# A change to a kernel

A Trainium2 kernel in raw Bass. Each change is traced through the code before it is run; then its result is given, and at the end why.

## The inputs

From the reference program:

~~~python
D_MODEL = 1024
BATCH = 1
SEQ = 256
DEPTH = 4
DEC_BATCH = 8
DEC_SEQ = 4
PAST_LEN = 2048
PAGE_SIZE = 128
N_MIXERS = 3
LAYER_MIXER = tuple(i % N_MIXERS for i in range(DEPTH))
N_GDN = LAYER_MIXER.count(0)
N_MLA = LAYER_MIXER.count(1)
N_MLSTM = LAYER_MIXER.count(2)
GDN_HEADS = D_MODEL // 128
GDN_DK = 128
GDN_DV = 128
GDN_CONV = 4
GDN_CHUNK = 64
GDN_QKV = GDN_HEADS * (2 * GDN_DK + GDN_DV)
GDN_Z = GDN_HEADS * GDN_DV
MLA_HEADS = D_MODEL // 128
MLA_NOPE = 128
MLA_ROPE = 64
MLA_V = 128
MLA_Q_RANK = 3 * D_MODEL // 8
MLA_KV_RANK = D_MODEL // 4
MLA_SCALE = (MLA_NOPE + MLA_ROPE) ** -0.5
ROPE_THETA = 10000.0
Q_BLOCK = 128
ML_HEADS = 4
ML_DK = D_MODEL // (2 * ML_HEADS)
ML_DV = D_MODEL // ML_HEADS
ML_CHUNK = 64
ML_QK = ML_HEADS * ML_DK
ML_V = ML_HEADS * ML_DV
D_FF = ((8 * D_MODEL // 3 + 127) // 128) * 128
EPS = 1e-6
kernel_name = 'hybrid_gdn_mla_mlstm_macaron_step'
~~~

The reference program's inputs, by name, type and shape:

~~~text
x_prompt: float32 [1, 256, 1024]
x_sample: float32 [8, 4, 1024]
state_gdn_S: float32 [2, 8, 8, 128, 128]
state_gdn_conv: float32 [2, 8, 3, 3072]
cache_mla_latent: float32 [1, 160, 128, 256]
cache_mla_rope: float32 [1, 160, 128, 64]
state_mlstm_C: float32 [1, 8, 4, 128, 256]
state_mlstm_n: float32 [1, 8, 4, 128]
state_mlstm_m: float32 [1, 8, 4]
page_table: int32 [8, 16]
norm_gains: float32 [4, 6, 1024]
w_ffn_up: float32 [4, 2, 1024, 5632]
w_ffn_down: float32 [4, 2, 2816, 1024]
gdn_w_in: float32 [2, 1024, 4112]
gdn_conv_w: float32 [2, 4, 3072]
gdn_a_log: float32 [2, 8]
gdn_dt_bias: float32 [2, 8]
gdn_norm_w: float32 [2, 128]
gdn_w_out: float32 [2, 1024, 1024]
mla_w_in: float32 [1, 1024, 704]
mla_q_norm: float32 [1, 384]
mla_kv_norm: float32 [1, 256]
mla_w_uq: float32 [1, 384, 1536]
mla_w_ukv: float32 [1, 256, 2048]
mla_w_out: float32 [1, 1024, 1024]
mlstm_w_in: float32 [1, 1024, 3080]
mlstm_i_bias: float32 [1, 4]
mlstm_f_bias: float32 [1, 4]
mlstm_w_out: float32 [1, 1024, 1024]
~~~

## The kernel

This version passes the check below. Parts that the changes do not touch are left out, as marked.

~~~python
from contextlib import ExitStack
import numpy as np
import concourse.bass as bass
from concourse import mybir
F32 = mybir.dt.float32
F32R = mybir.dt.float32r
I32 = mybir.dt.int32
ALU = mybir.AluOpType
ACT = mybir.ActivationFunctionType
AX = mybir.AxisListType
P = 128
D = 1024
KC = D // P
SEQ = 256
NB, NT = 8, 4
NS = NB * NT
T = SEQ + NS
# ... lines 18 to 23 left out
CH = 64
HG = 8
MH = 8
LH = 4
GQKV = 3 * HG * P
# ... lines 29 to 31 left out
QR, KVR, ROPE = 384, 256, 64
SCALE = (128 + 64) ** -0.5
LV = 6
NEG = -1e30
UNIT = 2048
NRAW = 4
NSPL = 2
def tables():
# ... lines 40 to 57 left out
    add = lambda keep: np.where(keep, 0.0, NEG).astype(np.float32)
    below = lambda l, r, c: (r // (2 << l) == c // (2 << l)) & (r >> l & 1 > 0) & (c >> l & 1 == 0)
    gdn = [("mask", np.concatenate([add(ck <= ci), add(ck < ci)], axis=1)),
# ... lines 61 to 70 left out
    gdn += [("pickcol", pickcol), ("seq", np.tile(seqcol, (4, 1))), ("keep", rows(~start_g)), ("eye", np.eye(HG, dtype=np.float32)),
# ... lines 72 to 76 left out
    half = ROPE // 2
# ... lines 78 to 85 left out
    mla = [("cos", np.concatenate([np.cos(ang)] * 2)), ("sin", np.concatenate([-np.sin(ang), np.sin(ang)])),
# ... lines 87 to 89 left out
    base = [("ident", np.eye(P, dtype=np.float32)), ("turn", np.eye(P, CH, dtype=np.float32)), ("ones", np.ones((P, P), np.float32))]
    return {"c_base": pack(base), "c_gdn": pack(gdn), "c_mla": pack(mla), "c_mlstm": pack(mls)}
# ... lines 92 to 102 stand in the diff
    ),
    "mla": dict(
# ... lines 105 to 124 left out
MIXERS = ("gdn", "mla", "mlstm")
DOWN_K = (6, 6, 5, 5)
NGAIN = DEPTH * 6 * KC
# ... lines 128 to 133 stand in the diff
        kind = MIXERS[MIXER[l]]
# ... lines 135 to 138 left out
def cols_units(w, k, start, stop, group=256):
    v = w.rearrange("(k p) n -> p k n", p=P)
    return [(v[:, 0:k, c:min(c + group, stop)], k, min(group, stop - c)) for c in range(start, stop, group)]
def units_of(sub, a):
    kind, l, n = sub
    if kind == "ffn":
# ... lines 145 to 155 left out
                k += nk
# ... lines 157 to 164 stand in the diff
        return (cols_units(w, KC, 0, QR + KVR + ROPE) + cols_units(a["mla_w_uq"][n], QR // P, 0, MH * 192, 384)
                + cols_units(a["mla_w_out"][n], KC, 0, D))
# ... lines 167 to 169 left out
def trunk(nc, a, subs):
# ... lines 171 to 176 left out
    for n, sub in enumerate(subs):
# ... lines 178 to 185 left out
    def sem(name):
        name = place[here[0]][name][0] if name in place.get(here[0], {}) else name
        if name not in sems:
            sems[name] = ctx.enter_context(nc.semaphore(name))
        return sems[name]
    def before(name):
        return place[here[0]][name][1] if name in place.get(here[0], {}) else 0
    def once(eng, name, v):
        eng.wait_ge(sem(name), v + before(name))
    with ctx:
        raw = [sb(f"raw{s}", [P, UNIT]) for s in range(NRAW)]
        split_at = nc.sbuf_base
        w_hi = [sb(f"w_hi{s}", [P, UNIT], F32R) for s in range(NSPL)]
# ... lines 199 to 201 left out
        xn_hi = sb("xn_hi", [P, KC, T], F32R)
        xn_lo = sb("xn_lo", [P, KC, T], F32R)
        base = sb("base", [P, 2 * P + CH])
        ident, swapped, ones = base[:, 0:P], base[:, CH:CH + P], base[:, P + CH:2 * P + CH]
        vec = sb("vec", [P, V_ALL])
        eps_t = sb("eps_t", [P, 4])
        rr = sb("rr", [P, 2, T])
        y = sb("y", [P, KC, T])
        sq_at = nc.sbuf_base
        sq = sb("sq", [P, KC, T])
        fbuf = sb("fbuf", [P, 2, 2, T])
        psum = ctx.enter_context(nc.psum_tensor("psum", [P, 8, 512], F32))
# ... lines 214 to 223 left out
        raw_in = [sem(f"raw_in{s}") for s in range(NRAW)]
        hi_ready, lo_ready, unit_used = sem("hi_ready"), sem("lo_ready"), sem("unit_used")
        ln_done = sem("ln_done")
        block = ctx.enter_context(nc.Block())
        units, ubase, uend = [], [], []
        for sub in subs:
# ... lines 230 to 235 left out
        def slot(u, i=0):
            return (u + sum(e + 2 <= u + (0 if isinstance(i, int) else 4) for e in entries)) % NSPL
# ... lines 238 to 245 left out
        def wview(buf, u):
            _, k, n = units[u]
            return buf[:, 0:k * n].rearrange("p (k n) -> p k n", k=k)
# ... lines 249 to 259 left out
        def sp_unit(sp, u):
            if u >= NRAW:
                sp.wait_ge(lo_ready, u - NRAW + 1)
            sp.dma_start(wview(raw[u % NRAW], u), units[u][0]).then_inc(raw_in[u % NRAW], 16)
        def act_split(act, u, i=0):
            if u >= NU:
                return
            act.wait_ge(raw_in[u % NRAW], 16 * i + 16 * (u // NRAW + 1))
            last_use = u - 2 if isinstance(i, int) and u - 2 in entries else u - NSPL + 1
# ... lines 269 to 274 stand in the diff
            dve.wait_ge(hi_ready, 4 * i + u + 1)
            dve.tensor_tensor(spread(w_lo[slot(u, i)], u), packed(raw[u % NRAW], u),
                              spread(w_hi[slot(u, i)], u).bitcast(F32), ALU.subtract).then_inc(lo_ready, 1)
        def pe_unit(pe, u, outs, hi, lo, start, stop, i=0, ready=None, late=0, leave=None):
            _, nk, n = units[u]
            pe.wait_ge(lo_ready, 4 * i + u + 1)
            wh, wl = wview(w_hi[slot(u, i)], u), wview(w_lo[slot(u, i)], u)
            for m, out in enumerate(outs):
                if late and m == 1:
                    pe.wait_ge(ln_done, late)
                c = slice(m * P, min((m + 1) * P, n))
                for k in range(nk):
                    if ready is not None and m == 0:
                        ready(k)
                    st, sp_ = start and k == 0, stop and k == nk - 1
                    pe.matmul(out, wh[:, k, c], hi(k), start=st, stop=False)
                    pe.matmul(out, wh[:, k, c], lo(k), start=False, stop=False)
                    last = pe.matmul(out, wl[:, k, c], hi(k), start=False, stop=sp_)
                if leave is not None and m == 0:
                    last.then_inc(half_used, 1)
                    pe_leave_part(pe, leave)
            last.then_inc(unit_used, 1)
# ... lines 297 to 310 left out
        y_copied, sq_ready, ss_done, r_ready = sem("y_copied"), sem("sq_ready"), sem("ss_done"), sem("r_ready")
        x_ready, xhi_ready, xlo_ready = sem("x_ready"), sem("xhi_ready"), sem("xlo_ready")
        H = KC // 2
        cuts = lambda n: KC if n < NSUB else H
        entered = lambda n: sum(cuts(m) for m in range(n))
        half_used = sem("half_used")
# ... lines 317 to 323 stand in the diff
            pool.tensor_tensor(sq_part, sq[:, 0:2, :], sq[:, 2:4, :], ALU.add).then_inc(sum_step, 1)
            for j, i in enumerate(chunks):
                pool.wait_ge(sq_ready, squares_before(q) + i + 1)
                pool.wait_ge(sum_step, done + j + 1)
                pool.tensor_tensor(sq_part, sq_part, sq[:, 2 * i:2 * i + 2, :], ALU.add).then_inc(sum_step, 1)
            pool.wait_ge(sum_step, done + len(chunks) + 1)
            pool.tensor_tensor(sq_total, sq_part[:, 0, :], sq_part[:, 1, :], ALU.add).then_inc(sq_sum, 1)
        def pe_filled(pe, u, bank, count):
            pe.wait_ge(hi_ready, u + 1)
            buf = w_hi[slot(u)]
            for _ in range(count):
# ... lines 335 to 345 stand in the diff
                pe.wait_ge(sq_ready, squares_before(2 * n + 1) + k - H + 2)
                last = pe.matmul(psum[:, 1, 0:T], ones, sq[:, k, :], start=False, stop=k == KC - 1)
            last.then_inc(ss_done, 1)
        def act_root(act, q):
            act.wait_ge(ss_done, q + 1)
            act.activation(rr[:, q % 2, :], psum[:, 1 if q % 2 else enter_bank(q // 2), 0:T], ACT.Ln, scale=1.0 / D,
                           bias=eps_t[:, 0:1]).then_inc(ln_done, 1)
            act.wait_ge(ln_done, q + 1)
            act.activation(rr[:, q % 2, :], rr[:, q % 2, :], ACT.Exp, scale=-0.5).then_inc(r_ready, 1)
        def act_square_x(act, n, i):
            q = 2 * n
            if q > 0:
                act.wait_ge(ss_done, q)
            act.activation(sq[:, 2 * i:2 * i + 2, :], x[:, 2 * i:2 * i + 2, :], ACT.Square).then_inc(sq_ready, 1)
        def act_enter(act, n):
# ... lines 361 to 363 left out
            for k in range(KC):
                act.wait_ge(x_ready, entered(n) + k + 1)
                act.activation(xn_hi[:, k, :], x[:, k, :], ACT.Copy, scale=gain(l, g, k)).then_inc(xhi_ready, 1)
                if k == 1:
# ... lines 368 to 377 stand in the diff
            dve.scalar_tensor_tensor(out=xn_lo[:, k, :], in0=x[:, k, :], scalar=gain(l, g, k),
                                     in1=xn_hi[:, k, :].bitcast(F32), op0=ALU.mult, op1=ALU.subtract).then_inc(xlo_ready, 1)
# ... lines 380 to 389 left out
        def xn(part):
            return lambda k: part[:, k, :]
# ... lines 392 to 397 left out
        def pe_enter(pe, n, outs):
# ... lines 399 to 402 left out
            for k in range(KC):
                pe.wait_ge(xhi_ready, entered(n) + k + 1)
                for g, out, c in outs:
                    hi, lo = weights[g]
                    pe.matmul(out, hi[:, k, c], xn_hi[:, k, :], start=k == 0, stop=False)
                    pe.matmul(out, lo[:, k, c], xn_hi[:, k, :], start=False, stop=False)
                pe.wait_ge(xlo_ready, entered(n) + k + 1)
                for i, (g, out, c) in enumerate(outs):
# ... lines 411 to 416 stand in the diff
                dve.wait_ge(sq_ready, squares_before(2 * n + 1) + i + 1 + (i == H - 1) * (k % 2))
                last = dve.tensor_scalar(y[:, k, :], psum[:, k, 0:T], gain(l, g, k), None, ALU.mult)
            last.then_inc(y_copied, 1)
        def act_square_y(act, n, i, u):
            if i == H - 1:
                act.wait_ge(half_used, n + 1)
                act.activation(sq[:, 2 * i, :], psum[:, 2 * i, 0:T], ACT.Square).then_inc(sq_ready, 1)
# ... lines 424 to 438 left out
        def pe_out(pe, n, u0, hi, lo, ready, first=0):
            for i in range(first, H):
                if subs[n][0] == "mlstm" and i == H - 1:
                    once(pe, "l_n_out", 1)
                pe_unit(pe, u0 + i, [psum[:, 2 * i, 0:T], psum[:, 2 * i + 1, 0:T]], hi, lo, True, True,
                        ready=ready if i == 0 else None, leave=n if i == H - 1 else None)
# ... lines 445 to 561 left out
        SP, PE, ACTE, DVE, POOL = {"ffn": sp_ffn}, {"ffn": pe_ffn}, {"ffn": act_ffn}, {"ffn": dve_ffn}, {}
# ... lines 563 to 573 left out
        if any(q[0] == "gdn" for q in subs):
# ... lines 575 to 587 left out
            CE, COLS = carve("g_ce", [P, 4, 18]), carve("g_cols", [P, 192])
# ... lines 589 to 638 left out
        rows8 = lambda r: y[0:HG, r, :]
        smp = lambda v: v[..., SEQ:T]
        tile = lambda p: slice(p * P, (p + 1) * P)
        chunk = lambda p, e: slice(p * P + e * CH, p * P + e * CH + CH)
        LNB, GG, GB, ED, SP_, AB, SSK, SSQ = 0, 1, 2, 3, 4, 6, 6, 7
        DBANK, KQBANK, ZBANK, XBANK, XTBANK = ((2, 3), (4, 5)), (6, 7), (2, 6), (4, 5), (3, 7)
        TBANK, UBANK, WBANK = (1, 1, 1, 1, 1, 1, 4, 5), ((2, 4), (3, 7)), ((5, 6), (0, 2))
        SUBANK, QSBANK, AYBANK, OBANK = (4, 5), (2, 6), (3, 7), (2, 6, 4, 5, 3, 7)
        halves = lambda e: slice(e * CH, (e + 1) * CH)
        quarter = lambda q: slice(q * NS, (q + 1) * NS)
        def sp_gdn(sp, n):
            gi, u0 = subs[n][2], ubase[n]
# ... lines 651 to 678 left out
            sp.dma_start(a["gdn_S_p"][gi, 0].rearrange("h d e -> d h e"), S[:]).then_inc(sem("g_sp_out"), 16)
# ... lines 680 to 682 left out
        def state_in(sp, gi, heads):
            for h in heads:
# ... lines 685 to 709 stand in the diff
                pool.memset(kqm[:], 0.0).then_inc(sem("g_zero"), 1)
                once(pool, "g_zero", 2 - g)
                for b in range(NB):
                    src = q4[:, 0:2, 4 * g:4 * g + 4, SEQ + NT * b:SEQ + NT * b + NT].rearrange("p a h t -> p h a t")
# ... lines 714 to 727 left out
            def added(k):
                g, half, hh = 1 - k // 8, k // 4 % 2, k % 4
# ... lines 730 to 744 left out
        def pe_gdn(pe, n):
            gi, u0 = subs[n][2], ubase[n]
            pe_enter(pe, n, [(0, psum[:, m, 0:T], tile(m)) for m in range(2)] + [(1, psum[0:32 + HG, 4, 0:T], slice(0, 32 + HG))])
            once(pe, "g_conv_in", 16)
            for k in range(3 * HG):
# ... lines 750 to 785 stand in the diff
            inverse_x(pe, 2)
# ... lines 787 to 830 left out
        def squares_summed(pe, j):
            if j == 0:
                once(pe, "g_hist", 1)
            once(pe, "g_sq", j + 5)
            for h in (2 * j, 2 * j + 1):
                for a_ in range(2):
                    last = pe.matmul(psum[32 * a_:32 * a_ + HG, 6 + a_, 0:T], gt("pickcol")[:, 7 - h:15 - h], SQ[:, a_, h, :],
                                     start=h == 0, stop=h == 7)
                    if h == 7:
                        last.then_inc(sem("g_ss"), 1)
        def gate_cols(pe):
# ... lines 842 to 845 left out
            for r, row in enumerate((SSQ, SSK, GG, LNB, ED)):
# ... lines 847 to 852 left out
                for q in range(4):
                    pe.matmul(psum[quarter(q), 4, 18 * r + 16:18 * r + 18], smp(rows8(row)), gt("pick")[:, 2 * q:2 * q + 2],
                              start=True, stop=True)
# ... lines 856 to 863 stand in the diff
            for k in range(KC):
                pe.matmul(out, wh[:, k, c], xn_hi[:, k, :], start=k == 0, stop=False)
                pe.matmul(out, wh[:, k, c], xn_lo[:, k, :], start=False, stop=False)
                last = pe.matmul(out, wl[:, k, c], xn_hi[:, k, :], start=False, stop=k == KC - 1)
            if t % 2 == 0:
                last.then_inc(sem("g_zt"), 1)
            else:
# ... lines 871 to 877 stand in the diff
                    once(pe, "g_trow_ready", q - 1)
                for k in range(4 * q, 4 * q + 4):
                    last = pe.transpose(psum[0:27, 2 + q % 2, (k % 4) * P:(k % 4 + 1) * P], tail[:, k, :], ident)
                last.then_inc(sem("g_tail_turned"), 1)
# ... lines 882 to 889 stand in the diff
                bank = psum[:, DBANK[g][k], :]
# ... lines 891 to 898 left out
            last.then_inc(sem("g_d"), 1)
# ... lines 900 to 910 left out
            last.then_inc(sem("g_kq"), 1)
        def turned(pe, t):
# ... lines 913 to 920 left out
            for hh in range(4):
                if g == 0:
                    last = pe.transpose(psum[:, TBANK[t], hh * P:(hh + 1) * P], q4[:, 1 + v, hh, tile(p)], ident)
                else:
                    for e in range(2):
                        last = pe.matmul(psum[halves(e), TBANK[t], hh * P:(hh + 1) * P], q4[:, 1 + v, 4 + hh, chunk(p, 1 - e)],
# ... lines 927 to 933 stand in the diff
            for g in range(2):
# ... lines 935 to 942 left out
            last.then_inc(sem("g_s1"), 1)
# ... lines 944 to 949 left out
            last.then_inc(sem("g_s1"), 1)
# ... lines 951 to 1002 left out
            last.then_inc(sem("g_s5"), 1)
# ... lines 1004 to 1087 left out
        def outputs_turned(pe, k):
# ... lines 1089 to 1096 left out
                for hh in range(4):
                    last = pe.transpose(psum[:, OBANK[k], hh * P:(hh + 1) * P], O[:, g, p, hh, :], (ident, swapped)[g])
# ... lines 1099 to 1134 stand in the diff
                    for p in range(2):
                        c = 8 * p + 4 * g + hh
# ... lines 1137 to 1139 left out
                last.then_inc(sem("g_dt"), 1)
# ... lines 1141 to 1143 left out
                               ).then_inc(sem("g_trow_ready"), 1)
# ... lines 1145 to 1147 left out
            def v_scaled(t):
                g, p = t // 4, t // 2 % 2
                once(act, "g_t", t + 1)
                for hh in range(4):
                    c = 8 * p + 4 * g + hh
                    last = act.activation(Vb[:, g, p, hh, :], psum[:, TBANK[t], hh * P:(hh + 1) * P], ACT.Copy,
# ... lines 1154 to 1163 stand in the diff
            act.activation(LK[:], COLS[:, 18:36], ACT.Ln, bias=eps_t[:, 0:1]).then_inc(sem("g_lk"), 1)
# ... lines 1165 to 1189 stand in the diff
                                      bias=BIAS[:, 16 + g:17 + g])
# ... lines 1191 to 1221 left out
            seq, cnt = sem("g_act_seq"), [1]
# ... lines 1223 to 1306 left out
        def act_gates(act, part):
            seq = sem("g_act_seq")
            if part == 0:
                once(act, "g_tab_in", 48)
                act.activation(gsm[:, 2:3], gsm[:, 1:2], ACT.Exp).then_inc(sem("g_alog"), 1)
                once(act, "g_abs", 1)
                act.activation(y[0:HG, AB:AB + 2, :], y[0:HG, AB:AB + 2, :], ACT.Exp, scale=-1.0).then_inc(seq, 1)
                act.wait_ge(seq, before("g_act_seq") + 1)
                act.activation(y[0:HG, AB:AB + 2, :], y[0:HG, AB:AB + 2, :], ACT.Ln, bias=ones[0:HG, 0:1]
                               ).then_inc(sem("g_lnp"), 1)
                return
            once(act, "g_gl", 1)
            act.activation(gsm[:, 4:16], gsm[:, 4:16], ACT.Exp).then_inc(sem("g_egl"), 1)
            act.preload_act_table_set("silu_and_others")
        def conv_silu(act, i):
            once(act, "g_conv", i + 1)
            act.activation(qkv[:, 2 * i:2 * i + 2, 0:SEQ], cacc[:, i % 2, :, 0:SEQ], ACT.Silu)
            for k in range(2):
                last = act.activation(smp(qkv[:, 2 * i + k, :]).rearrange("p (b t) -> p b t", b=NB),
                                      cacc[:, i % 2, k, 3 + SEQ:CW].rearrange("p (b t) -> p b t", b=NB)[:, :, 0:NT],
                                      ACT.Silu)
            last.then_inc(sem("g_silu"), 1)
            if i < 8:
                once(act, "g_silu", i + 1)
                act.activation(SQ[:, i // 4, i % 4 * 2:i % 4 * 2 + 2, :], qkv[:, 2 * i:2 * i + 2, :], ACT.Square
                               ).then_inc(sem("g_sq"), 1)
        def dve_gdn(dve, n):
            gi, u0 = subs[n][2], ubase[n]
            seq, cnt = sem("g_dve_seq"), [0]
            def step(ins):
# ... lines 1337 to 1342 stand in the diff
            once(dve, "g_tab_in", 48)
# ... lines 1344 to 1352 stand in the diff
            once(dve, "g_gate_read", 2)
            step(dve.tensor_scalar(rows8(SP_), rows8(SP_), gsm[:, 0:1], None, ALU.add))
# ... lines 1355 to 1401 stand in the diff
            col = lambda k: COLS[:, 18 * k:18 * k + 18]
            def decayed(g):
# ... lines 1404 to 1410 left out
                step(dve.tensor_tensor(B[g][:], gt("id2")[:, None, :].to_broadcast([P, 8, CH]),
# ... lines 1412 to 1417 stand in the diff
                    dve.tensor_tensor(R[g], psum[:, ZBANK[g], :].rearrange("q (n i) -> q n i", n=8),
# ... lines 1419 to 1423 left out
            def k_scaled(t):
                g, p = t // 4, t // 2 % 2
                once(dve, "g_t", t + 1)
                cols = slice(8 * p + 4 * g, 8 * p + 4 * g + 4)
                for k, dst in ((1, Kb), (2, KD)):
# ... lines 1429 to 1435 stand in the diff
            stt(out=CE[:, 0], in0=LK[:], scalar=0.5, in1=col(3), op0=ALU.mult, op1=ALU.add)
            dve.tensor_copy(CE[:, 3], col(2))
# ... lines 1438 to 1449 stand in the diff
            m2s = M2s[:].rearrange("q g a i -> q (g a i)")
# ... lines 1451 to 1484 left out
            def updated(k):
                g, half, hh = 1 - k // 8, k // 4 % 2, k % 4
# ... lines 1487 to 1564 left out
        def gates(dve, step):
# ... lines 1566 to 1575 left out
            dve.tensor_copy(gsm[:, 8:16, None], g4[:, :, NT - 1:NT]).then_inc(sem("g_gl"), 1)
# ... lines 1577 to 1579 left out
            dve.tensor_tensor(smp(rows8(ED)).rearrange("h (b t) -> h b t", b=NB),
                              g4[:, :, NT - 1:NT].to_broadcast([HG, NB, NT]), g4, ALU.subtract).then_inc(sem("g_rows"), 1)
        def hist(dve, i):
# ... lines 1583 to 1594 stand in the diff
            LC = 256
# ... lines 1596 to 1607 left out
            LCOL = carve("l_col", [P, 158])
# ... lines 1609 to 1619 left out
            LFT = [lf[:, 512 * k:512 * k + 512].rearrange("p (h i) -> p h i", h=4) for k in range(4)]
            LFS = [lf[:, 2048 + P * g:2048 + P * g + P].rearrange("p (h i) -> p h i", h=4) for g in range(2)]
# ... lines 1622 to 1631 left out
        NBANK, CBANK, LOBANK = ((2, 3, 4, 5), (4, 5, 2, 3)), (4, 5, 2, 3), (4, 2, 6, 5, 3, 6)
# ... lines 1633 to 1684 left out
        def pe_mlstm(pe, n):
# ... lines 1686 to 1689 left out
            for i in range(1, 8):
                if 2 <= i < 6:
                    once(pe, "l_kq", i - 1)
                elif i >= 6:
                    once(pe, "l_v", i - 5)
# ... lines 1695 to 1702 stand in the diff
                    for t, (cols, _, _) in enumerate(token_tiles):
# ... lines 1704 to 1991 left out
            def step(ins):
                cnt[0] += 1
                ins.then_inc(seq, 1)
                dve.wait_ge(seq, before("l_dve_seq") + cnt[0])
# ... lines 1996 to 2205 left out
        LSLOTS, RSLOTS = 4, 3
# ... lines 2207 to 2516 left out
            def step(ins):
                cnt[0] += 1
                ins.then_inc(seq, 1)
                act.wait_ge(seq, before("a_act_seq") + cnt[0])
# ... lines 2521 to 2621 left out
            def step(ins):
                cnt[0] += 1
                ins.then_inc(seq, 1)
                dve.wait_ge(seq, before("a_dve_seq") + cnt[0])
# ... lines 2626 to 2755 left out
        for src, r0, cnt in ((a["norm_gains"].rearrange("l n (k p) -> (l n k) p", p=P), V_GAIN, NGAIN),
                             (a["gdn_conv_w"].rearrange("g j (k p) -> (g j k) p", p=P), V_CONV, NCONV),
                             (a["gdn_norm_w"], V_GN, 2),
                             (a["mla_q_norm"].rearrange("g (k p) -> (g k) p", p=P), V_QN, QR // P),
                             (a["mla_kv_norm"].rearrange("g (k p) -> (g k) p", p=P), V_KVN, KVR // P)):
# ... lines 2761 to 2820 left out
        def _(dve):
# ... lines 2822 to 2839 left out
            for t, (cols, _, _) in enumerate(token_tiles):
                m = cols.stop - cols.start
                for half in range(2):
                    dve.wait_ge(sem("rows_turned"), 2 * t + half + 1)
                    dve.tensor_copy(xin(t)[0:m, 512 * half:512 * half + 512],
                                    psum[0:m, 2 * t + half + 2, :]).then_inc(out_rows, 1)
        @block.gpsimd
# ... lines 2847 to 2853 stand in the diff
INS = ["x_prompt", "x_sample", "state_gdn_S", "state_gdn_conv", "cache_mla_latent", "cache_mla_rope",
# ... lines 2855 to 2878 left out
~~~

## The check

Each version is built for the chip and then run in the instruction-level simulator with its race detector on. The run must end, and the outputs must be finite and agree with the reference within bounds. A version can fail by a data race, a semaphore race, a deadlock, NaN or inf, wrong values, a read of memory that it has not written, or a refusal by the build. The simulator fills memory that was never written with NaN and refuses most reads of bytes that still belong to an earlier tile. The race detector takes semaphore waits and drains, with what follows from them, as order. Queue order serves between TensorE's matmuls and transposes, except in the row-tile case below; on another engine it does not order a compute instruction's write after an earlier compute instruction's read, whatever the distance. It also counts as data races, when nothing orders them, two engines on one PSUM bank and 32-partition quadrant, reads included; two matmuls from different row tiles of one tiling mode into one bank and quadrant; and two Pool instructions in which different Q7 cores both read or both write the same 16 partitions, the cores being counted from each operand's start partition. A wait on an engine's compute instruction covers its earlier compute instructions. Most reads of SBUF or PSUM bytes last written under another tensor's name are refused, padding included.

## Change 1, to the kernel above

~~~diff
--- before.py
+++ after.py
@@ -92,11 +92,11 @@
 SIGNALS = {
     "gdn": dict(
         g_tab_in=48, g_conv_in=16, g_conv_out=32, g_s_in0=64, g_s_in1=64, g_s_out0=64, g_s_out1=64, g_sp_out=16,
-        g_hist_turned=1, g_tail_turned=6, g_ss=2, g_cols=1, g_zt=4, g_zs=4, g_d=2, g_kq=2, g_t=8, g_s1=2, g_s2=1, g_s3=1, g_s4=1, g_s5=2,
+        g_hist_turned=1, g_tail_turned=6, g_ss=2, g_cols=1, g_zt=2, g_zs=4, g_d=2, g_kq=2, g_t=8, g_s1=2, g_s2=1, g_s3=1, g_s4=1, g_s5=2,
         g_s6=1, g_s7=1, g_x_done=10, g_z_done=10, g_xt_done=10, g_u=4, g_w=4, g_ws=6, g_qs=4, g_su=8, g_ay=4, g_ot=6, g_ssu=16, g_ssu_copied=8, g_ay_copied=2,
-        g_evac=20, g_silu=12, g_sq=8, g_act_seq=4, g_lnp=1, g_alog=1, g_egl=1, g_lk=1, g_ce=1, g_trow_ready=6, g_dt=2,
+        g_evac=14, g_silu=12, g_sq=8, g_act_seq=4, g_lnp=1, g_alog=1, g_egl=1, g_lk=1, g_ce=1, g_trow_ready=6, g_dt=2,
         g_dts=1, g_tv=4, g_x=10, g_s_x=1, g_s_xt2=1, g_s_y=1, g_ue=4, g_qe=4, g_ms=5, g_ro=3, g_on=6, g_o_hi=6,
-        g_dve_seq=47, g_cbuf_normed=12, g_tail_normed=1, g_z_normed=4, g_hist=1, g_cbuf_half=2, g_cbuf_set=1, g_conv=12, g_tail=12, g_gate_read=2, g_abs=1, g_gl=1,
+        g_dve_seq=11, g_hist_in=10, g_tap=12, g_tapped=24, g_z_in=4, g_hist=1, g_cbuf_half=2, g_cbuf_set=1, g_conv=12, g_tail=12, g_gate_read=2, g_abs=1, g_gl=1,
         g_rows=1, g_egx=1, g_ssr=2, g_colc=1, g_tabr=1, g_e=1, g_m2=2, g_xt=12, g_tk=4, g_s_xt=1, g_s_kv=1, g_s_r=1, g_s_rhs=1,
         g_s_o=1, g_r=10, g_we=4, g_y=6, g_s=8, g_o=4, g_mq=3, g_f=6, g_o_split=6, g_s_new=8, g_s_odd=8,
         g_zero=2, g_kqm=2, g_s0d=8, g_ym=2, g_se=6,
@@ -128,6 +128,8 @@
 NCONV = 2 * 4 * (GQKV // P)
 V_GAIN, V_CONV, V_GN = 0, NGAIN, NGAIN + NCONV
 V_QN, V_KVN, V_ALL = V_GN + 2, V_GN + 2 + QR // P, V_GN + 2 + QR // P + KVR // P
+GDN_ORDER = (0, 1, 12, 2, 3, 4, 13, 5, 6, 7, 8, 9, 10, 11, 14, 15)
+GDN_TURNS = 14
 def sublayers():
     subs, seen = [], {}
     for l in range(DEPTH):
@@ -157,8 +159,8 @@
         return out
     if kind == "gdn":
         w = a["gdn_w_in"][n]
-        return (cols_units(w, KC, 0, 256) + cols_units(w, KC, GQKV + HG * P, GQKV + HG * P + 2 * HG)
-                + cols_units(w, KC, 256, GQKV + HG * P)
+        proj = cols_units(w, KC, 0, GQKV + HG * P)
+        return ([proj[0]] + cols_units(w, KC, GQKV + HG * P, GQKV + HG * P + 2 * HG) + [proj[i] for i in GDN_ORDER[1:]]
                 + cols_units(a["gdn_w_out"][n], KC, 0, D))
     if kind == "mla":
         w = a["mla_w_in"][n]
@@ -269,6 +271,14 @@
             if last_use > 0:
                 act.wait_ge(unit_used, 4 * i + last_use)
             act.activation(spread(w_hi[slot(u, i)], u), packed(raw[u % NRAW], u), ACT.Copy).then_inc(hi_ready, 1)
+        def act_split_half(act, u, part):
+            half = slice(H * part, H * part + H)
+            if part == 0:
+                act.wait_ge(raw_in[u % NRAW], 16 * (u // NRAW + 1))
+                act.wait_ge(unit_used, u - 2)
+            ins = act.activation(wview(w_hi[slot(u)], u)[:, half], wview(raw[u % NRAW], u)[:, half], ACT.Copy)
+            if part == 1:
+                ins.then_inc(hi_ready, 1)
         def dve_split(dve, u, i=0):
             if u >= NU:
                 return
@@ -317,7 +327,9 @@
         squares_before = lambda q: H * q + q // 2
         sq_sum, sum_step = sem("sq_sum"), sem("sum_step")
         sq_part, sq_total = fbuf[:, 0], fbuf[:, 1, 0, :]
-        steps_before = lambda q: 5 * (q // 2) + 3 * (q % 2)
+        pooled = lambda m: sum(s_[0] in ("ffn", "mla") for s_ in subs[:m])
+        summed = lambda q: (q + 1) // 2 + pooled(q // 2 + 1)
+        steps_before = lambda q: 2 * (q // 2) + 3 * pooled((q + 1) // 2)
         def pool_sums(pool, q):
             done, chunks = steps_before(q), range(2, H if q % 2 == 0 else H - 1)
             pool.wait_ge(sq_ready, squares_before(q) + (2 if q % 2 else H))
@@ -335,11 +347,17 @@
                 pe.matmul(psum[:, bank, 0:T], buf[:, 0:P], buf[:, 256:256 + T], start=True, stop=True)
         enter_bank = lambda n: 3 if subs[n][0] in ("ffn", "mla") else 5
         def pe_enter_sums(pe, n):
-            pe.wait_ge(sq_sum, 2 * n + 1)
+            pe.wait_ge(sq_sum, summed(2 * n))
             pe.matmul(psum[:, enter_bank(n), 0:T], ones, sq_total, start=True, stop=True).then_inc(ss_done, 1)
+        def pe_enter_pair(pe, n, i):
+            pe.wait_ge(sq_ready, squares_before(2 * n) + i + 1)
+            for k in (2 * i, 2 * i + 1):
+                last = pe.matmul(psum[:, enter_bank(n), 0:T], ones, sq[:, k, :], start=k == 0, stop=k == KC - 1)
+            if i == H - 1:
+                last.then_inc(ss_done, 1)
         def pe_leave_part(pe, n):
             pe.wait_ge(y_copied, H * n + 1)
-            pe.wait_ge(sq_sum, 2 * n + 2)
+            pe.wait_ge(sq_sum, summed(2 * n + 1))
             pe.matmul(psum[:, 1, 0:T], ones, sq_total, start=True, stop=False)
         def pe_leave_sums(pe, n):
             for k in range(2 * H - 2, 2 * H):
@@ -368,10 +386,10 @@
                     if n == 0:
                         act_second(act, 0)
                     act.activation(eps_t[:, 2:3], eps_t[:, 0:1], ACT.Copy).then_inc(hi_ready, 1)
-                if k % 2 == 1 and k < KC - 1:
+                if k % 2 == 1:
                     act_square_x(act, n, k // 2)
-            act_split(act, ubase[n] + 2)
-            act_square_x(act, n, H - 1)
+                elif k in (2, 4):
+                    act_split_half(act, ubase[n] + 2, k // 2 - 1)
         def dve_low_x(dve, n, k):
             l, g = subs[n][1], pre_gain(subs[n])
             dve.wait_ge(xhi_ready, entered(n) + k + 1)
@@ -411,6 +429,10 @@
                     last = pe.matmul(out, weights[g][0][:, k, c], xn_lo[:, k, :], start=False, stop=k == KC - 1)
                     if k == KC - 1 and (i + 1 == len(outs) or outs[i + 1][0] > g):
                         last.then_inc(unit_used, 1)
+                if subs[n][0] in ("gdn", "mlstm") and k in (4, 6, 7):
+                    pe_enter_pair(pe, n, (4, 6, 7).index(k))
+            if subs[n][0] in ("gdn", "mlstm"):
+                pe_enter_pair(pe, n, H - 1)
         def dve_take_y(dve, n, i):
             l, g = subs[n][1], post_gain(subs[n])
             for k in (2 * i, 2 * i + 1):
@@ -685,25 +707,6 @@
                 sp.dma_start(S0[h], a["state_gdn_S"][gi, :, h].rearrange("b d e -> d b e")).then_inc(sem(f"g_s_in{h // 4}"), 16)
         def pool_gdn(pool, n):
             u0 = ubase[n]
-            by_token = lambda v: v.rearrange("p k (b t) -> p k b t", b=NB)
-            pool.wait_ge(r_ready, 2 * n + 1)
-            once(pool, "g_cbuf_set", 1)
-            rp, rs = rr[:, 0:1, 0:SEQ], by_token(smp(rr[:, 0:1, :]))
-            for i in range(12):
-                once(pool, "g_evac", i + 1)
-                v = cbuf[:, i % 2, :, 3:3 + SEQ]
-                pool.tensor_tensor(v, v, rp.to_broadcast([P, 2, SEQ]), ALU.mult)
-                v = by_token(cbuf[:, i % 2, :, 3 + SEQ:CW])[:, :, :, 3:7]
-                pool.tensor_tensor(v, v, rs.to_broadcast([P, 2, NB, NT]), ALU.mult).then_inc(sem("g_cbuf_normed"), 1)
-            once(pool, "g_tail", 12)
-            v = tail[:, :, 0:3]
-            pool.tensor_tensor(v, v, rp[:, :, SEQ - 3:SEQ].to_broadcast([P, 3 * HG, 3]), ALU.mult)
-            v = by_token(tail[:, :, 3:27])
-            pool.tensor_tensor(v, v, rs[:, :, :, 1:4].to_broadcast([P, 3 * HG, NB, 3]), ALU.mult).then_inc(sem("g_tail_normed"), 1)
-            for j in range(4):
-                once(pool, "g_evac", 14 + 2 * j)
-                v = gz[:, 2 * j:2 * j + 2, :]
-                pool.tensor_tensor(v, v, rr[:, 0:1, :].to_broadcast([P, 2, T]), ALU.mult).then_inc(sem("g_z_normed"), 1)
             pool.wait_ge(unit_used, u0 + 17)
             for g in (1, 0):
                 kqm = KQM[g][slot(u0 + 16)]
@@ -750,36 +753,30 @@
                 last = pe.transpose(psum[:, 6 + k // 12, (k % 12) * 24:(k % 12) * 24 + 24],
                                     crow[:, k * P:(k + 1) * P], ident[0:24, 0:24])
             last.then_inc(sem("g_hist_turned"), 1)
-            for i in range(12):
-                if i >= 2:
-                    once(pe, "g_evac", i - 1)
-                    once(pe, "g_tail", i - 1)
-                if i > 0:
-                    pe_unit(pe, u0 + 1 + i, [psum[:, 2 * (i % 2), 0:T], psum[:, 2 * (i % 2) + 1, 0:T]], xn(xn_hi), xn(xn_lo),
-                            True, True, ready=(lambda k: pe_enter_sums(pe, n) if k == 6 else None) if i == 1 else None)
-                if 6 <= i < 10:
-                    squares_summed(pe, i - 6)
-                elif i == 10:
+            for t in range(1, GDN_TURNS):
+                if t >= 2:
+                    once(pe, "g_evac", t - 1)
+                b = 2 * (t % 2)
+                pe_unit(pe, u0 + 1 + t, [psum[:, b, 0:T], psum[:, b + 1, 0:T]], xn(xn_hi), xn(xn_lo), True, True)
+                if t in (7, 9, 10, 11):
+                    squares_summed(pe, (7, 9, 10, 11).index(t))
+                elif t == 12:
                     gate_cols(pe)
-            z_tile(pe, n, 0)
+            z_tile(pe, n, 4)
             decays(pe, 0)
             products(pe, 0)
-            z_tile(pe, n, 1)
             decays(pe, 1)
-            z_tile(pe, n, 2)
-            z_tile(pe, n, 3)
+            z_tile(pe, n, 5)
             tails_turned(pe, 0)
             products(pe, 1)
             tails_turned(pe, 1)
             inverse_first(pe, 0)
-            z_tile(pe, n, 4)
+            z_tile(pe, n, 6)
             tails_turned(pe, 2)
             inverse_first(pe, 1)
-            z_tile(pe, n, 5)
             inverse_z(pe, 1)
-            z_tile(pe, n, 6)
+            z_tile(pe, n, 7)
             inverse_x(pe, 1)
-            z_tile(pe, n, 7)
             sample_pairs(pe)
             inverse_z(pe, 2)
             sample_small(pe, 0)
@@ -856,8 +853,10 @@
             pe.matmul(psum[:, 4, 90:186], ones[0:HG, :], gsm[:, 16:112], start=True, stop=True).then_inc(sem("g_cols"), 1)
         def z_tile(pe, n, t):
             u = ubase[n] + 13 + t // 2
-            once(pe, "g_evac", 11 if t < 2 else 11 + t)
-            once(pe, "g_tail", 11)
+            if t < 6:
+                once(pe, "g_evac", GDN_TURNS - 1)
+            else:
+                once(pe, "g_z_in", t - 5)
             pe.wait_ge(lo_ready, u + 1)
             wh, wl = wview(w_hi[slot(u)], u), wview(w_lo[slot(u)], u)
             out, c = psum[:, t % 2, 0:T], tile(t % 2)
@@ -871,7 +870,7 @@
                 last.then_inc(unit_used, 1)
         def tails_turned(pe, r):
             if r == 0:
-                once(pe, "g_tail_normed", 1)
+                once(pe, "g_tail", 12)
                 once(pe, "g_dt", 1)
             for q in (2 * r, 2 * r + 1):
                 if q >= 2:
@@ -882,8 +881,7 @@
         def decays(pe, g):
             if g == 0:
                 once(pe, "g_tabr", 1)
-                once(pe, "g_evac", 12)
-                once(pe, "g_tail", 12)
+                once(pe, "g_evac", GDN_TURNS)
             else:
                 once(pe, "g_colc", 1)
             for k in range(2):
@@ -927,7 +925,7 @@
                                          ident, start=True, stop=True)
             last.then_inc(sem("g_t"), 1)
         def sample_pairs(pe):
-            once(pe, "g_evac", 20)
+            once(pe, "g_z_in", 4)
             once(pe, "g_silu", 12)
             pe.matmul(psum[:, 0, 0:P].rearrange("q (n i) -> q n i", n=2), ident_r[:],
                       smask_r[:, None, :].to_broadcast([P, 2, 2 * NS]), start=True, stop=False)
@@ -1099,36 +1097,38 @@
             last.then_inc(sem("g_ot"), 1)
         def act_gdn(act, n):
             gi, u0 = subs[n][2], ubase[n]
-            for i in range(12):
-                if i not in (0, 2):
-                    act_split(act, u0 + i + 2)
-                if i == 1:
-                    act_root(act, 2 * n)
-                    act_gates(act, 0)
-                    act_split(act, u0 + 4)
-                act.wait_ge(unit_used, u0 + i + 2)
-                b = 2 * (i % 2)
-                src = psum[:, b:b + 2, :]
-                by_token = lambda v: v.rearrange("p k (b t) -> p k b t", b=NB)
+            by_token = lambda v: v.rearrange("p k (b t) -> p k b t", b=NB)
+            def first_tap(i):
+                slot_, r = i % 2, V_CONV + gi * 4 * 3 * HG + 2 * i
                 if i >= 2:
                     once(act, "g_conv", i - 1)
-                    act.activation(by_token(cbuf[:, i % 2, :, 3 + SEQ:CW])[:, :, :, 0:3], by_token(chist[:, 2 * i:2 * i + 2, :]), ACT.Copy)
-                act.activation(cbuf[:, i % 2, :, 3:3 + SEQ], src[:, :, 0:SEQ], ACT.Copy)
-                act.activation(by_token(cbuf[:, i % 2, :, 3 + SEQ:CW])[:, :, :, 3:7], by_token(src[:, :, SEQ:T]), ACT.Copy
-                               ).then_inc(sem("g_evac"), 1)
-                act.activation(tail[:, 2 * i:2 * i + 2, 0:3], src[:, :, SEQ - 3:SEQ], ACT.Copy)
-                act.activation(by_token(tail[:, 2 * i:2 * i + 2, 3:27]), by_token(src[:, :, SEQ:T])[:, :, :, 1:4], ACT.Copy
-                               ).then_inc(sem("g_tail"), 1)
-                if i == 1:
+                    act.activation(by_token(cbuf[:, slot_, :, 3 + SEQ:CW])[:, :, :, 0:3], by_token(chist[:, 2 * i:2 * i + 2, :]),
+                                   ACT.Copy).then_inc(sem("g_hist_in"), 1)
+                    once(act, "g_hist_in", i - 1)
+                    once(act, "g_silu", i - 1)
+                else:
+                    once(act, "g_cbuf_set", 1)
+                once(act, "g_evac", GDN_ORDER.index(i) + 1)
+                for k in range(2):
+                    last = act.activation(cacc[:, slot_, k, 0:CW - 3], cbuf[:, slot_, k, 0:CW - 3], ACT.Copy,
+                                          scale=vec[:, r + k:r + k + 1])
+                last.then_inc(sem("g_tap"), 1)
+                act.activation(tail[:, 2 * i:2 * i + 2, 0:3], cbuf[:, slot_, :, SEQ:SEQ + 3], ACT.Copy)
+                act.activation(by_token(tail[:, 2 * i:2 * i + 2, 3:27]), by_token(cbuf[:, slot_, :, 3 + SEQ:CW])[:, :, :, 4:7],
+                               ACT.Copy).then_inc(sem("g_tail"), 1)
+            act_split(act, u0 + 3)
+            act_root(act, 2 * n)
+            first_tap(0)
+            act_gates(act, 0)
+            for t in range(1, GDN_TURNS):
+                i = GDN_ORDER[t]
+                act_split(act, u0 + 3 + t)
+                if i < 12:
+                    first_tap(i)
+                if t == 1:
                     act_gates(act, 1)
-                if i >= 1:
-                    conv_silu(act, i - 1)
-            def z_copy(t):
-                if t % 2 == 0:
-                    once(act, "g_zt", t // 2 + 1)
-                else:
-                    act.wait_ge(unit_used, u0 + 14 + t // 2)
-                act.activation(gz[:, t, :], psum[:, t % 2, 0:T], ACT.Copy).then_inc(sem("g_evac"), 1)
+                if GDN_ORDER[t - 1] < 12:
+                    conv_silu(act, GDN_ORDER[t - 1])
             def decay(g):
                 once(act, "g_d", g + 1)
                 for hh in range(4):
@@ -1154,10 +1154,11 @@
                                           scale=CE[:, 0, c:c + 1])
                 last.then_inc(sem("g_tv"), 1)
             def z_silu(j):
-                once(act, "g_z_normed", j + 1)
+                if j < 2:
+                    once(act, "g_evac", GDN_TURNS)
+                else:
+                    once(act, "g_z_in", 2 * j - 2)
                 act.activation(gz[:, 2 * j:2 * j + 2, :], gz[:, 2 * j:2 * j + 2, :], ACT.Silu).then_inc(sem("g_zs"), 1)
-            act_split(act, u0 + 14)
-            z_copy(0)
             conv_silu(act, 11)
             act.preload_act_table_set("natural_log_exp_and_others")
             once(act, "g_colc", 1)
@@ -1165,25 +1166,16 @@
             once(act, "g_e", 1)
             act.activation(CE[:], CE[:], ACT.Exp).then_inc(sem("g_ce"), 1)
             decay(0)
-            z_copy(1)
-            act_split(act, u0 + 15)
             decay(1)
-            z_copy(2)
-            z_copy(3)
-            act_split(act, u0 + 16)
+            act_split(act, u0 + 17)
             for q in range(4):
                 tail_rows(q)
             x_copy(0, 0)
-            z_copy(4)
             tail_rows(4)
             tail_rows(5)
             x_copy(0, 1)
-            z_copy(5)
-            act_split(act, u0 + 17)
-            z_copy(6)
             x_copy(1, 0)
             x_copy(1, 1)
-            z_copy(7)
             once(act, "g_s1", 1)
             for g in range(2):
                 last = act.activation(M2s[:, g].rearrange("q a i -> q (a i)"), psum[:, 0, 64 * g:64 * g + 64], ACT.Exp,
@@ -1337,6 +1329,37 @@
                 cnt[0] += 1
                 ins.then_inc(seq, 1)
                 dve.wait_ge(seq, before("g_dve_seq") + cnt[0])
+            by_token = lambda v: v.rearrange("p k (b t) -> p k b t", b=NB)
+            stt = dve.scalar_tensor_tensor
+            def evacuated(t):
+                i, b = GDN_ORDER[t], 2 * (t % 2)
+                dve.wait_ge(unit_used, u0 + 2 + t)
+                if i < 12:
+                    if i >= 2:
+                        once(dve, "g_tail", i - 1)
+                        once(dve, "g_conv", i - 1)
+                    dve.tensor_tensor(cbuf[:, i % 2, :, 3:3 + SEQ], psum[:, b:b + 2, 0:SEQ],
+                                      rr[:, 0:1, 0:SEQ].to_broadcast([P, 2, SEQ]), ALU.mult)
+                    last = dve.tensor_tensor(by_token(cbuf[:, i % 2, :, 3 + SEQ:CW])[:, :, :, 3:7],
+                                             by_token(psum[:, b:b + 2, SEQ:T]),
+                                             by_token(rr[:, 0:1, SEQ:T]).to_broadcast([P, 2, NB, NT]), ALU.mult)
+                else:
+                    j = i - 12
+                    last = dve.tensor_tensor(gz[:, 2 * j:2 * j + 2, :], psum[:, b:b + 2, 0:T],
+                                             rr[:, 0:1, :].to_broadcast([P, 2, T]), ALU.mult)
+                last.then_inc(sem("g_evac"), 1)
+            def tap(i, j):
+                if j == 1:
+                    once(dve, "g_tap", i + 1)
+                for k in range(2):
+                    r = V_CONV + (gi * 4 + j) * 3 * HG + 2 * i + k
+                    dst = cacc[:, i % 2, k, 0:CW - 3]
+                    last = stt(out=dst, in0=cbuf[:, i % 2, k, j:j + CW - 3], scalar=vec[:, r:r + 1], in1=dst, op0=ALU.mult, op1=ALU.add)
+                last.then_inc(sem("g_conv" if j == 3 else "g_tapped"), 1)
+            def last_taps(i):
+                for j in (2, 3):
+                    once(dve, "g_tapped", 2 * i + j - 1)
+                    tap(i, j)
             dve_split(dve, u0 + 2)
             for s in range(2):
                 last = dve.memset(cbuf[:, s, :, 0:3], 0.0)
@@ -1344,9 +1367,15 @@
             dve.tensor_copy(ident_r[:], ident)
             dve.tensor_copy(mask_r[:], gt("mask"))
             dve.tensor_copy(smask_r[:], gt("smask")).then_inc(sem("g_tabr"), 1)
+            once(dve, "g_hist_turned", 1)
+            step(dve.tensor_copy(chist.rearrange("p (a k) t -> p a (k t)", a=2), psum[:, 6:8, 0:288]))
+            dve.tensor_copy(chist[:, 0, 0:1], chist[:, 0, 0:1]).then_inc(sem("g_hist"), 1)
+            once(dve, "g_hist", 1)
+            for i in range(2):
+                hist(dve, i)
             dve_split(dve, u0 + 3)
-            dve.wait_ge(unit_used, u0 + 2)
             dve.wait_ge(r_ready, 2 * n + 1)
+            evacuated(0)
             dve.scalar_tensor_tensor(out=rows8(SP_ + 1), in0=psum[0:HG, 4, 0:T], scalar=-1.0, in1=rr[0:HG, 0, :],
                                      op0=ALU.mult, op1=ALU.mult).then_inc(sem("g_gate_read"), 1)
             dve.tensor_tensor(rows8(SP_), psum[32:32 + HG, 4, 0:T], rr[32:32 + HG, 0, :], ALU.mult).then_inc(sem("g_gate_read"), 1)
@@ -1355,47 +1384,29 @@
             both = y[0:HG, SP_:SP_ + 2, :]
             dve.scalar_tensor_tensor(out=y[0:HG, AB:AB + 2, :], in0=both, scalar=-1.0, in1=both, op0=ALU.mult, op1=ALU.max
                                      ).then_inc(sem("g_abs"), 1)
-            once(dve, "g_hist_turned", 1)
-            step(dve.tensor_copy(chist.rearrange("p (a k) t -> p a (k t)", a=2), psum[:, 6:8, 0:288]))
-            dve.tensor_copy(chist[:, 0, 0:1], chist[:, 0, 0:1]).then_inc(sem("g_hist"), 1)
-            once(dve, "g_hist", 1)
-            for s in range(2):
-                hist(dve, s)
-            for i in range(12):
-                if 2 < i < 11:
-                    dve_split(dve, u0 + i + 2)
-                if i == 0:
-                    dve_split(dve, u0 + 4)
+            tap(0, 1)
+            for t in range(1, GDN_TURNS):
+                i, was = GDN_ORDER[t], GDN_ORDER[t - 1]
+                evacuated(t)
+                if t == 12:
+                    for q, row in enumerate((SSQ, SSK)):
+                        once(dve, "g_ss", q + 1)
+                        dve.tensor_copy(rows8(row), psum[32 * q:32 * q + HG, 6 + q, 0:T]).then_inc(sem("g_ssr"), 1)
+                if was < 12:
+                    last_taps(was)
+                dve_split(dve, u0 + 3 + t)
+                if t == 1:
                     gates(dve, step)
-                elif i == 2:
+                elif t == 2:
                     once(dve, "g_egl", 1)
                     dve.tensor_tensor(gsm[:, 16:112].rearrange("h (c k) -> h c k", c=12),
                                       gsm[:, 4:16, None].to_broadcast([HG, 12, HG]),
                                       gt("eye")[:, None, :].to_broadcast([HG, 12, HG]), ALU.mult).then_inc(sem("g_egx"), 1)
-                elif i == 10:
-                    for t, row in enumerate((SSQ, SSK)):
-                        once(dve, "g_ss", t + 1)
-                        dve.tensor_copy(rows8(row), psum[32 * t:32 * t + HG, 6 + t, 0:T]).then_inc(sem("g_ssr"), 1)
-                elif i == 11:
-                    once(dve, "g_cols", 1)
-                    dve.tensor_copy(COLS[:, 0:186], psum[:, 4, 0:186]).then_inc(sem("g_colc"), 1)
-                    dve_split(dve, u0 + 13)
-                once(dve, "g_cbuf_normed", i + 1)
-                if i >= 2:
-                    once(dve, "g_silu", i - 1)
-                for j in range(4):
-                    for k in range(2):
-                        r = V_CONV + (gi * 4 + j) * 3 * HG + 2 * i + k
-                        src, dst = cbuf[:, i % 2, k, j:j + CW - 3], cacc[:, i % 2, k, 0:CW - 3]
-                        if j == 0:
-                            last = dve.tensor_scalar(dst, src, vec[:, r:r + 1], None, ALU.mult)
-                        else:
-                            last = dve.scalar_tensor_tensor(out=dst, in0=src, scalar=vec[:, r:r + 1], in1=dst,
-                                                            op0=ALU.mult, op1=ALU.add)
-                    if j < 3:
-                        step(last)
-                last.then_inc(sem("g_conv"), 1)
-            stt = dve.scalar_tensor_tensor
+                if i < 12:
+                    tap(i, 1)
+            once(dve, "g_cols", 1)
+            dve.tensor_copy(COLS[:, 0:186], psum[:, 4, 0:186]).then_inc(sem("g_colc"), 1)
+            last_taps(11)
             four = lambda v: v.rearrange("q (h e) -> q h e", h=4)
             two = lambda v: v.rearrange("q (g e) -> q g e", g=2)
             sc = lambda k: CE[:, k, 16:18, None].to_broadcast([P, 2, P])
@@ -1412,6 +1423,12 @@
                                        M2[g][:, :, :, 1, :].rearrange("q h p i -> q (h p) i"), ALU.subtract))
                 dve.tensor_tensor(XT[g][:], B[g][:], gt("first")[:, None, :].to_broadcast([P, 8, CH]), ALU.mult
                                   ).then_inc(sem("g_xt"), 1)
+            def z_evacuated(t):
+                if t % 2 == 0:
+                    once(dve, "g_zt", t // 2 - 1)
+                else:
+                    dve.wait_ge(unit_used, u0 + 14 + t // 2)
+                dve.tensor_tensor(gz[:, t, :], psum[:, t % 2, 0:T], rr[:, 0, :], ALU.mult).then_inc(sem("g_z_in"), 1)
             def masked_z(l):
                 for g in range(2):
                     once(dve, "g_z_done", 2 * (l - 1) + g + 1)
@@ -1429,7 +1446,6 @@
                     last = dve.tensor_tensor(dst[:, g, p], four(psum[:, TBANK[t], :]),
                                              CE[:, k, cols, None].to_broadcast([P, 4, P]), ALU.mult)
                 last.then_inc(sem("g_tk"), 1)
-            dve_split(dve, u0 + 14)
             once(dve, "g_colc", 1)
             once(dve, "g_lk", 1)
             stt(out=BIAS[:], in0=col(2), scalar=-1.0, in1=LK[:], op0=ALU.mult, op1=ALU.subtract)
@@ -1438,12 +1454,14 @@
             dve.tensor_tensor(CE[:, 2], col(4), LK[:], ALU.subtract)
             dve.tensor_tensor(CE[:, 1], col(3), col(2), ALU.add).then_inc(sem("g_e"), 1)
             dve.tensor_scalar(QE[:], col(0), EPS * P, EPS * EPS * P, ALU.mult, ALU.add)
+            z_evacuated(4)
             decayed(0)
-            dve_split(dve, u0 + 15)
+            z_evacuated(5)
             decayed(1)
-            dve_split(dve, u0 + 16)
+            dve_split(dve, u0 + 17)
+            z_evacuated(6)
             masked_z(1)
-            dve_split(dve, u0 + 17)
+            z_evacuated(7)
             xt_copy(1)
             once(dve, "g_s1", 1)
             once(dve, "g_dts", 1)
@@ -1583,12 +1601,10 @@
             for k in range(2):
                 last = dve.tensor_copy(cbuf[:, i % 2, k, 3 + SEQ:CW].rearrange("p (b t) -> p b t", b=NB)[:, :, 0:3],
                                        chist[:, 2 * i + k, :].rearrange("p (b t) -> p b t", b=NB))
-            if i < 2:
-                last.then_inc(sem("g_cbuf_half"), 1)
-                if i == 1:
-                    once(dve, "g_cbuf_half", 2)
-                    dve.memset(cbuf[:, 1, 1, 0:3], 0.0).then_inc(sem("g_cbuf_set"), 1)
-            return last
+            last.then_inc(sem("g_cbuf_half"), 1)
+            if i == 1:
+                once(dve, "g_cbuf_half", 2)
+                dve.memset(cbuf[:, 1, 1, 0:3], 0.0).then_inc(sem("g_cbuf_set"), 1)
         SP["gdn"], PE["gdn"], ACTE["gdn"], DVE["gdn"], POOL["gdn"] = sp_gdn, pe_gdn, act_gdn, dve_gdn, pool_gdn
         if any(q[0] == "mlstm" for q in subs):
             w[0] = 0
@@ -1695,8 +1711,7 @@
                     once(pe, "l_vs", i - 5)
                 u, b = u0 + 1 + i, 2 * (i % 2)
                 if i < 4:
-                    pe_unit(pe, u, [psum[:, b, 0:T], psum[:, b + 1, 0:T]], xn(xn_hi), xn(xn_lo), True, True,
-                            ready=(lambda k: pe_enter_sums(pe, n) if k == 6 else None) if i == 1 else None)
+                    pe_unit(pe, u, [psum[:, b, 0:T], psum[:, b + 1, 0:T]], xn(xn_hi), xn(xn_lo), True, True)
                 else:
                     pe.wait_ge(lo_ready, u + 1)
                     wh, wl = wview(w_hi[slot(u)], u), wview(w_lo[slot(u)], u)
@@ -2847,7 +2862,8 @@
         def _(pool):
             for n, sub in enumerate(subs):
                 here[0] = n
-                pool_sums(pool, 2 * n)
+                if sub[0] in ("ffn", "mla"):
+                    pool_sums(pool, 2 * n)
                 if sub[0] in POOL:
                     POOL[sub[0]](pool, n)
                 pool_sums(pool, 2 * n + 1)
~~~

### Trace

1. The diff, in order.
- SIGNALS: g_zt 4→2, g_evac 20→14, g_dve_seq 47→11; g_hist_in, g_tap, g_tapped, g_z_in added; three *_normed names removed.
- GDN_ORDER and units_of: weight units reordered so z units 12 and 13 run inside the conv turns.
- act_split_half: unit ubase+2 split in two halves during act_enter.
- pooled/summed/steps_before: Pool sums entry squares only for ffn and mla.
- pe_enter_pair: PE sums sq directly into bank 5 for gdn and mlstm.
- pool_gdn: normalising block removed.
- pe_gdn, z_tile, tails_turned, decays, sample_pairs: new order and waits.
- act_gdn: first_tap replaces PSUM copies; z copies removed.
- dve_gdn: evacuated, tap, z_evacuated; hist moved earlier.
- pe_mlstm and the Pool main loop follow.

2. Unit order. GQKV + HG*P = 4096, so proj has 16 units. The list is proj[0], gates, then proj[GDN_ORDER[t]] at u0+1+t. Turn 1 is u0+2, turn 13 is u0+14 (proj 11); u0+15 and u0+16 are proj 14 and 15. z_tile has `u = ubase[n] + 13 + t // 2`: t=4 gives u0+15, t=6 gives u0+16. Columns match gz indices: i=12 writes gz 0:2, i=13 writes 2:4, z_evacuated writes 4..7.

3. Counts. g_evac: 14 evacuated calls. g_hist_in: i=2..11, 10. g_tapped: j=1,2 for 12 tiles, 24. g_zt: t=4,6, 2. g_dve_seq: the removed loop had 12*3 = 36 steps, 47-36 = 11. All agree, so before() offsets for the second gdn stay right.

4. Pool counts. summed(2n) = n + pooled(n+1): n leave sums plus the entries so far. summed(2n+1) = n+1+pooled(n+1). An even q has 1+2 steps, an odd one 1+1: steps_before(2n) = 2n+3*pooled(n), and (2n+1) uses pooled(n+1). Correct. Can Pool overwrite sq_part or sq_total early? Its odd pass waits sq_ready of y squares, downstream of unit_used of output units that PE issues after reading the former total. Closed.

5. pe_enter_pair. sq_ready for i is squares_before(2n)+i+1; ACT squares at k=1,3,5,7, no wait on PE's current work beyond ss_done q. Pairs 0,1,2 follow k=4,6,7, then pair 3; first start k==0, last stop k==7. Bank 5 differs from outputs 0,1 and gate bank 4. Earlier y reads of bank 5 are before x_ready and xhi_ready. Rewriting sq in act_square_y waits half_used, a later PE instruction. Closed.

6. act_split_half. The old wait for u=ubase+2 was last_use u-2, if ubase is in entries; the new wait is unit_used u-2, the same. Halves are k 0:4 and 4:8 of an 8-chunk unit (mla's third unit is 8x192). hi_ready rises on part 1, which covers part 0. The ffn unit lines are left out.

7. First conv trips. DVE: dve_split(u0+2), hist after g_hist_turned, dve_split(u0+3), r_ready, evacuated(0). ACT: act_split(u0+3) needs unit_used u0+2 (entry done), act_root, first_tap(0) after g_cbuf_set and g_evac 1, then act_gates(0) on g_abs. DVE produces g_abs before `tap(0, 1)`, which needs g_tap 1. No cycle. At t=1 ACT splits u0+4 after turn 1, first_tap(1) needs g_evac 2, then g_gl; DVE gives evac 2, last_taps(0), splits u0+4, runs gates. The taps wait g_tapped 1 and 2, matching increments. g_conv 1 releases conv_silu(0).

8. Slot reuse, t=3, i=2. evacuated waits g_tail 1 (ACT tail read, and the earlier first-tap read, of slot 0) and g_conv 1 (DVE taps). first_tap(2) waits g_conv 1 before writing history columns; those are disjoint from DVE's 3:7 columns. It waits its own g_hist_in 1 before reading, and g_silu 1 before overwriting cacc. tap(2,1) waits g_tap 3; tap(2,2) waits g_tapped 5: 2+2+1. Reads of cbuf by DVE follow its own write through g_evac→g_tap. The VectorE page of the Trainium skill warns that the engine's pipeline drain does not make a same-engine read safe; here semaphores stand.

9. Around the z turn: t=6 is i=13, t=7 is i=5, needing g_conv 4 and g_tail 4; last_taps(3) ran at t=5 and last_taps(4) at t=6. t=7 has was=13, no taps. Fine.

10. squares_summed at turns 7, 9, 10, 11 needs g_sq 5..8, from conv_silu(4..7) at ACT t=6, 8, 9, 10. Each depends on DVE turns no later than PE's finished one. g_ss is complete after turn 11; DVE waits at t=12 after evacuated(12), which PE issues next. gate_cols follows turn 12. No cycle.

11. PSUM in the turns. Turn t takes banks 2*(t%2), +1, and waits g_evac t-1, covering turn t-2. z_tile 4,5 use banks 0,1 after g_evac 13 (turn 12); decays(0) uses 2,3 after g_evac 14. z6 waits g_z_in 1, z7 waits g_z_in 2; sample_pairs waits 4 for bank 0. ACT no longer reads these banks, so the dropped PE g_tail waits protect nothing there. The PSUM page allows VectorE at most one PSUM tensor input; each multiplication has one, rr being SBUF.

12. Tail of the DVE queue. z4 evacuated needs g_zt 1; decayed(0); z5 needs unit_used u0+16; PE reaches z5 after decays(1), needing only g_colc visibly. decayed(1) needs products(1), which follows z5. dve_split(u0+17) needs ACT's split, which waits unit_used u0+16, satisfied by z5. z6 follows inverse_first(0); masked_z(1) follows inverse_z(1); z7 then precedes inverse_x(1). No cycle.

13. ACT's act_split(u0+17) now precedes tail_rows. Could SP issue that unit only after the tail output? The sp_gdn lines are left out; nothing printed shows it.

14. Does anything overwrite cbuf after g_conv 12 while ACT still copies tail 11? g_tap fires before the tail copies. DVE's next writes wait g_lk and later ACT signals, which cover them. tails_turned waits g_tail 12. Carved overlaps, such as gz written sooner, are in lines left out.

15. mlstm: ready argument removed, pe_enter supplies ss_done; ffn and mla keep pool_sums. Consistent, though its pe_enter call is left out.

16. The riskiest new access is the shared cbuf/cacc hand-off between DVE and ACT, closed by `once(dve, "g_tail", i - 1)` with `once(act, "g_conv", i - 1)` and `once(act, "g_silu", i - 1)`. No printed fault was found; the residual risk is hidden aliasing or SP order. The forecast is a pass.

Verdict before the run: it passes the check (chance of passing: 73 in 100).

### Result

The version passed the check. It also gave the right result on a Trainium2 chip.

## Why change 1 passed

A near version failed with a data race:

~~~text
RaceCondition: Single-core race (core 0)
WRITE(g_cbuf_86) without proper synchronization with prior op READ(g_cbuf_86) which is DVE instruction #197, but this WRITE is only synchronized with DVE instructions through #196.
Prior Instruction I-22708 : DVE TensorScalarPtr wait:S[mix55]>=6 out=[dt.float32@g_cacc_87_set:[[1260, 128], [1, 312]]] in=[dt.float32@g_cbuf_86_set+3:[[1260, 128], [1, 312]], dt.float32@vec_set+268:[[391, 128], [1, 1]], dt.float32@g_cacc_87_set:[[1260, 128], [1, 312]]] op0=AluOpType.mult reverse0=False op1=AluOpType.add reverse1=False apply_transpose=False is_tensor_scalar_addr=False is_scalar_tensor_tensor=True is_tensor_tensor_scan=False negate_second_output=False 
[cut]
~~~

From that version to this one:

~~~diff
--- before.py
+++ after.py
@@ -97,5 +97,5 @@
         g_evac=14, g_silu=12, g_sq=8, g_act_seq=4, g_lnp=1, g_alog=1, g_egl=1, g_lk=1, g_ce=1, g_trow_ready=6, g_dt=2,
         g_dts=1, g_tv=4, g_x=10, g_s_x=1, g_s_xt2=1, g_s_y=1, g_ue=4, g_qe=4, g_ms=5, g_ro=3, g_on=6, g_o_hi=6,
-        g_dve_seq=47, g_hist_in=10, g_tap=12, g_tapped=24, g_z_in=4, g_hist=1, g_cbuf_half=2, g_cbuf_set=1, g_conv=12, g_tail=12, g_gate_read=2, g_abs=1, g_gl=1,
+        g_dve_seq=11, g_hist_in=10, g_tap=12, g_tapped=24, g_z_in=4, g_hist=1, g_cbuf_half=2, g_cbuf_set=1, g_conv=12, g_tail=12, g_gate_read=2, g_abs=1, g_gl=1,
         g_rows=1, g_egx=1, g_ssr=2, g_colc=1, g_tabr=1, g_e=1, g_m2=2, g_xt=12, g_tk=4, g_s_xt=1, g_s_kv=1, g_s_r=1, g_s_rhs=1,
         g_s_o=1, g_r=10, g_we=4, g_y=6, g_s=8, g_o=4, g_mq=3, g_f=6, g_o_split=6, g_s_new=8, g_s_odd=8,
@@ -1106,4 +1106,5 @@
                                    ACT.Copy).then_inc(sem("g_hist_in"), 1)
                     once(act, "g_hist_in", i - 1)
+                    once(act, "g_silu", i - 1)
                 else:
                     once(act, "g_cbuf_set", 1)
@@ -1337,4 +1338,5 @@
                     if i >= 2:
                         once(dve, "g_tail", i - 1)
+                        once(dve, "g_conv", i - 1)
                     dve.tensor_tensor(cbuf[:, i % 2, :, 3:3 + SEQ], psum[:, b:b + 2, 0:SEQ],
                                       rr[:, 0:1, 0:SEQ].to_broadcast([P, 2, SEQ]), ALU.mult)
~~~

The easiest place to break is the reuse of a `cbuf` slot two tiles later. DVE now both writes the slot (`evacuated`) and reads it (`tap`). The rule, from the check, is that outside TensorE queue order does not order a compute instruction's write after an earlier compute instruction's read.

The near version lacked `once(dve, "g_conv", i - 1)`. Its message names a read at `g_cbuf` offset 3, `vec` offset 268, waiting for 6. In the code 192 + 72 + 4 = 268 and 2*2 + 3 - 1 = 6 give tile 2, `j=3`, first half. The write is not printed; ACT's history copy into that slot for tile 4 already waits for `g_conv` 3, which leaves tile 4's `evacuated`, at t=5. There `g_tail` 3 covers only ACT's work on tile 2, and DVE's latest covering wait is `g_tapped` 6, which matches #196. The read #197 is left open. With the added line, `g_conv` 3, raised by the later half of the same tap, covers it.

The added `once(act, "g_silu", i - 1)` is the counterpart on ACT: the rewrite of `cacc` after `conv_silu` read it. By the check's rule it is redundant: the wait on `g_hist_in` just before it is for a copy that ACT issues after `conv_silu(i - 2)`, and so covers that read too (its lone absence: not run). The third differing line, the `g_dve_seq` count, guards no access to `cbuf`.

The trace in hindsight. Step 8 decided it: it names both `g_tail` 1 and `g_conv` 1 for `evacuated`, and `g_silu` 1 for `cacc`. Step 16 is false where it says the hand-off is "closed by" `once(dve, "g_tail", i - 1)`, `once(act, "g_conv", i - 1)` and the silu wait: the line that closes the reported pair is `once(dve, "g_conv", i - 1)`, omitted there. The counts of steps 3, 4, 9 and 10 hold on recount.

Step 5 says too much of `act_square_y`: the `half_used` wait printed there stands under `if i == H - 1`, and the lines for the other pairs are left out.

Steps 5, 6, 12, 13, 14 and 15 rest partly on left-out lines (the rest of `act_square_y`, `entries`, ffn units, `products`, `sp_gdn`, carved layout, the mlstm entry). The pass settles the SP-order and aliasing doubts for the simulator, and the chip gave the right result.

To carry over. When the writer of a rotating buffer moves to the engine that also reads it, check that a semaphore wait or an explicit drain covers the last of that engine's own reads before the slot is rewritten; a wait on the other engine's reader does not, unless that reader had itself waited for those reads.
